# A change to a kernel

A Trainium2 kernel in raw Bass. Each change is traced through the code before it is run; then its result is given, and at the end why.

## The inputs

From the reference program:

~~~python
D_MODEL = 1024
BATCH = 1
SEQ = 512
DEPTH = 1
D_MIX = D_MODEL
D_HGRN = D_MIX // 2
HGRN_HEAD_DIM = 128
HGRN_HEADS = D_HGRN // HGRN_HEAD_DIM
HGRN_CHUNK = 64
D_ATTN = D_MIX - D_HGRN
ATTN_HEAD_DIM = 64
ATTN_HEADS = D_ATTN // ATTN_HEAD_DIM
DILATED_PATTERNS = ((128, 1), (512, 4), (2048, 16))
D_IN_PROJ = 4 * D_HGRN + 3 * D_ATTN
N_EXPERTS = 32
TOP_K = 4
D_EXPERT = D_MODEL
SWIGLU_ALPHA = 1.702
SWIGLU_LIMIT = 7.0
MOE_BLOCK = 128
NORM_EPS = 1e-6
kernel_name = 'hymba_hgrn2_dilated_moe_block'
_drawn_inputs = setup_inputs
def setup_inputs(seed: int = 0) -> dict:
    key = jax.random.key(seed)
    ks = jax.random.split(key, 16)
    f32 = jnp.float32
    nrm = lambda k, shape, scale: jax.random.normal(k, shape, f32) * scale
    return {
        'x': jax.random.normal(ks[0], (BATCH, SEQ, D_MODEL), f32),
        'norm1_g': 1.0 + nrm(ks[1], (DEPTH, D_MODEL), 0.02),
        'w_in': nrm(ks[2], (DEPTH, D_MODEL, D_IN_PROJ), D_MODEL ** -0.5),
        'hgrn_lb_logits': nrm(ks[3], (DEPTH + 1, D_HGRN), 0.5),
        'hgrn_norm_g': 1.0 + nrm(ks[4], (DEPTH, D_HGRN), 0.02),
        'attn_norm_g': 1.0 + nrm(ks[5], (DEPTH, D_ATTN), 0.02),
        'w_out': nrm(ks[6], (DEPTH, D_MIX, D_MODEL), D_MIX ** -0.5),
        'norm2_g': 1.0 + nrm(ks[7], (DEPTH, D_MODEL), 0.02),
        'router_w': nrm(ks[8], (DEPTH, D_MODEL, N_EXPERTS), D_MODEL ** -0.5),
        'router_b': nrm(ks[9], (DEPTH, N_EXPERTS), 0.01),
        'w_up': nrm(ks[10], (DEPTH, N_EXPERTS, D_MODEL, 2 * D_EXPERT), D_MODEL ** -0.5),
        'b_up': nrm(ks[11], (DEPTH, N_EXPERTS, 2 * D_EXPERT), 0.01),
        'w_down': nrm(ks[12], (DEPTH, N_EXPERTS, D_EXPERT, D_MODEL), D_EXPERT ** -0.5),
        'b_down': nrm(ks[13], (DEPTH, N_EXPERTS, D_MODEL), 0.01),
        'final_norm_g': 1.0 + nrm(ks[14], (D_MODEL,), 0.02),
    }
def setup_inputs(seed=0):
    import zlib
    import numpy as np
    out = dict(_drawn_inputs(seed))
    spreads = {}
    factors = {'hgrn_norm_g': 3.163, 'b_up': 8.0, 'b_down': 8.0, 'final_norm_g': 2.872}
    for name, (base, spread) in spreads.items():
        noise = np.random.default_rng([zlib.crc32(name.encode()), seed]).standard_normal(out[name].shape)
        drawn = base * np.exp(spread * noise) if base else spread * noise
        out[name] = __import__('jax').numpy.asarray(drawn.astype(out[name].dtype))
    for name, factor in factors.items():
        out[name] = (out[name] * factor).astype(out[name].dtype)
    return out
~~~

## The kernel

This version passes the check below. Parts that the changes do not touch are left out, as marked.

~~~python
import math
from contextlib import ExitStack
import numpy as np
import concourse.bass as bass
from concourse import mybir
F32 = mybir.dt.float32
F32R = mybir.dt.float32r
I32 = mybir.dt.int32
ALU = mybir.AluOpType
ACT = mybir.ActivationFunctionType
AX = mybir.AxisListType
P = 128
SEQ = 512
TT = SEQ // P
D = 1024
DK = D // P
HALF = D // 2
# ... lines 18 to 22 left out
NE = 32
TOPK = 4
NF = 2 * D
# ... lines 26 to 34 left out
UPC = DK
DNC = DK // 2
# ... lines 37 to 40 left out
def shape_constants():
    p = np.arange(P)[:, None]
    f = np.arange(P)[None, :]
    cols = {}
    cols["ident"] = (p == f) * 1.0
    cols["ones"] = np.ones((P, P))
    cols["before"] = (p < f) * 1.0
    cols["iota"] = np.broadcast_to(f, (P, P)) * 1.0
    blocks = []
    for delta in range(TT - 1, -1, -1):
        d = P * delta + p - f
        count = np.zeros((P, P))
        for window, dil in PATTERNS:
            count += (d >= 0) & (d % dil == 0) & (d // dil <= window // dil)
        blocks.append(np.where(count > 0, np.log(np.maximum(count, 1)) * DH ** 0.5, NEG))
    cols["pairs"] = np.concatenate(blocks, 1)
    cols["chunk_causal"] = ((p // CH == f // CH) & (p <= f)) * 1.0
    cols["chunk_go"] = np.broadcast_to((np.arange(SEQ) % CH != 0)[None, :], (P, SEQ)) * 1.0
    cols["tile_go"] = np.broadcast_to((np.arange(TT * NE) % NE != 0)[None, :], (P, TT * NE)) * 1.0
    cols["free"] = np.concatenate([p >= 2, np.where(p < 2, p, 0)], 1) * 1.0
    cols["tok"] = P * np.arange(TT)[None, :] + p - SEQ
    cols["tok_one"] = np.stack([cols["tok"], np.ones((P, TT))], 2).reshape(P, 2 * TT)
    cols["minus_p"] = -1.0 * p
    cols["dump_row"] = np.concatenate([SEQ + p, 0 * p], 1)
    cols["expert_row"] = (p % NE == np.arange(NE + 2)[None, :]) * 1.0
    cols["item"] = np.broadcast_to(np.arange(MAXX)[None, :], (P, MAXX)) * 1.0
    at, where = 0, {}
    for name, a in cols.items():
        where[name] = (at, at + a.shape[1])
        at += a.shape[1]
    return np.concatenate(list(cols.values()), 1).astype(np.float32), where
def hybrid_moe_block(nc, x, norm1_g, w_in, lb_logits, hgrn_g, attn_g, w_out, norm2_g, router_w,
# ... lines 73 to 77 left out
    normed_dram = nc.dram_tensor("normed_rows", (SEQ + P, D), F32, kind="Internal").ap()
    acc_dram = nc.dram_tensor("residual_rows", (SEQ + P, D), F32, kind="Internal").ap()
    ctx = ExitStack()
    with ctx:
        sems = {}
        def S(name):
            if name not in sems:
                sems[name] = ctx.enter_context(nc.semaphore(name))
            return sems[name]
        top = [16512]
        def at(name, shape, dt=F32):
            size = int(np.prod(shape[1:])) * 4
# ... lines 90 to 94 left out
        def cst(name):
            a, b = where[name]
            return C[:, a:b]
        ident, ones = cst("ident"), cst("ones")
        fm0 = top[0]
        bias_hl = at("bias_hl", [64, NF + D], F32R)
        pos_t = at("pos_t", [P, TT, NE + 2])
        vals_t = at("vals_t", [P, TT, NE + 2, 2])
        row_t = at("row_t", [P, NE + 2], I32)
        gate_t = at("gate_t", [P, NE + 2])
# ... lines 105 to 109 left out
        def over(name, shape, offset, dt=F32):
            return nc.alloc_sbuf_tensor_at(name, shape, dt, offset=offset)
        X = at("x_rows", [P, TT, D])
        ht0 = top[0]
        HT = at("h_T", [P, DK, SEQ])
        wb0 = top[0]
        Wb = at("w_buf", [P, 2, DK, 512])
# ... lines 117 to 122 left out
        v0 = top[0]
# ... lines 124 to 127 left out
        oa0 = top[0]
        OA = at("attn_rows", [P, TT, HALF])
        rw_sb = at("router_w_sb", [P, DK, NE])
        hg0 = top[0]
# ... lines 132 to 144 left out
        HX = over("h_high", [P, DK, SEQ], ht0, F32R)
        HL = over("h_low", [P, DK, SEQ], shared, F32R)
        WPH = over("w_in_high", [P, 4, DK, P], wb0, F32R)
        WPL = over("w_in_low", [P, 4, DK, P], wb0 + 16384, F32R)
        WPR = over("w_in_raw", [P, 2, DK, P], oa0)
        XN = over("x_scaled", [P, TT, D], fk0)
        junk = over("x_sq", [P, D], g0)
        ZR = over("zero_rows", [P, D], hg0)
        E = over("scores", [P, 2, 1280], fk0)
        PTs = over("probs_T", [P, 2, 1280], fk0 + 10240)
# ... lines 155 to 165 stand in the diff
        slot_at = [(hg0 if n < 6 else fk0 - 6 * 8192 if n < 9 else fk0 - RAW * 8192) + n * 8192 for n in range(RAW)]
        raw = [over(f"w_raw{n}", [P, NF], slot_at[n]) for n in range(RAW)]
        wl = [over(f"w_low{n}", [P, NF], slot_at[n], F32R) for n in range(RAW)]
        assert fk0 + 3 * 8192 <= g0
        wh = over("w_high", [P, SPL, NF], g0, F32R)
        assert g0 + SPL * 8192 <= hg0
        top[0] = shared
        XG = at("gathered", [P, D])
        xh = at("x_high", [P, DK, P], F32R)
        xl = at("x_low", [P, DK, P], F32R)
        gl0 = top[0]
        GL = at("glu", [P, D])
        LN = at("lin", [P, D])
        SG = at("sig", [P, D])
        ah = at("a_high", [P, DK, P], F32R)
        al0 = top[0]
        al = at("a_low", [P, DK, P], F32R)
        y0 = top[0]
        Y = at("y_rows", [P, D])
# ... lines 185 to 193 left out
        assert top[0] <= fk0 - 3 * 8192
        SEL = over("slot_sel", [P, TT, P], y0)
        FU = over("up_fold", [P, NF], gl0 + 4096, F32R)
        FY = over("down_fold", [P, D], y0, F32R)
        FM = over("fold", [P, P], fm0, F32R)
        items = over("item_work", [P, 2, MAXX, NE], gl0 + 4096)
        itw = over("block_work", [P, 1 + 2 * TT, NE], gl0 + 8192)
        itf2 = over("item_small", [P, MAXX], gl0 + 8192 + 1536)
        TA = over("turn_sel", [P, TOPK, TT, P], gl0 + 4096)
        TB = over("turn_vals", [P, TOPK, TT, NE, 2], gl0)
        TW = over("turn_work", [P, TOPK, TT, NE], al0)
        TP = over("turn_pos_work", [P, TOPK, TT, NE], al0 + 2048)
        order_work = over("order_work", [P, 6 * NE], al0)
        XF = over("final_rows", [P, TT, D], shared)
        GF = over("final_g_rows", [P, D], shared + 16384)
        YF = over("final_out", [P, TT, D], shared + 16384 + 4096)
        PS = ctx.enter_context(nc.psum_tensor("psum", [P, 8, 512], F32))
# ... lines 211 to 222 left out
        rtmp = small[:, 192:224]
# ... lines 224 to 232 left out
        jobs = [("vec",)] + [("hT", k) for k in range(DK)]
# ... lines 234 to 287 left out
        T = PS[:, 6:8, :].rearrange("p b (k m) -> p (b k) m", m=P)
        Tflat = PS[:, 6:8, :].rearrange("p b f -> p (b f)")
# ... lines 290 to 293 left out
        t_full, t_free = S("t_full"), S("t_free")
        sel_ready, idxg_ready, idxs_ready = S("sel_ready"), S("idxg_ready"), S("idxs_ready")
        slot_ready, turns_ready = S("slot_ready"), S("turns_ready")
        gathered, acc_added, blocks_added = S("gathered"), S("acc_added"), S("blocks_added")
        xh_ready, ah_ready, bsu_ready, bsd_ready = S("xh_ready"), S("ah_ready"), S("bsu_ready"), S("bsd_ready")
# ... lines 299 to 301 left out
        order_ready, ids_ready = S("order_ready"), S("ids_ready")
# ... lines 303 to 314 left out
        FIRST = Chunks(0, 0, 0)
        SECOND = Chunks(0, 0, UPC)
        END = Chunks(0, 0, UPC + NC * (NE - 1))
        THIRD = Chunks(0, 0, UPC + NC)
        LAST = Chunks(0, 0, UPC + NC * (NE - 2))
        def big_chunks(i):
            return Chunks(i, 2 * NC, UPC + 2 * NC)
        def small_chunks(i):
# ... lines 323 to 333 stand in the diff
        @block.sync
        def _(sp):
            xv = x.rearrange("(t p) d -> p t d", p=P)
            for i in range(TT):
# ... lines 338 to 345 left out
            for c in range(4 * len(GORDER)):
                if c == 2:
                    sp.wait_ge(S("zero_rows"), 1)
                    sp.dma_start(acc_dram[SEQ:SEQ + P, :], ZR[:, :]).then_inc(S("zeros_out"), 16)
                    sp.dma_start(normed_dram[SEQ:SEQ + P, :], ZR[:, :]).then_inc(S("zeros_out"), 16)
                if c == 6:
                    for n in range(2):
                        sp.dma_start(bias_raw[n * NE:(n + 1) * NE, 0:NF], b_up).then_inc(S("bias_in"), 16)
                        sp.dma_start(bias_raw[n * NE:(n + 1) * NE, NF:NF + D], b_down).then_inc(S("bias_in"), 16)
# ... lines 355 to 366 left out
            def load(q, n, m, e):
# ... lines 368 to 370 left out
                if kind == "up":
                    src = w_up[bass.ds(e, 1), c * P:(c + 1) * P, :].rearrange("e p n -> p (e n)")
                    dst = raw[q.slot(m, RAW)][:, :]
                else:
                    src = w_down[bass.ds(e, 1), 2 * c * P:2 * (c + 1) * P, :].rearrange("e (p t) n -> p (e t n)", t=2)
# ... lines 376 to 383 left out
            for n in range(6):
                load(FIRST, n, n, 0)
            sp.wait_ge(S("attn_read"), AH)
            sp.dma_start(G2[:, :], norm2_g.to_broadcast([P, D])).then_inc(S("g2_in"), 16)
            load(FIRST, 6, 6, 0)
            load(FIRST, 7, 7, 0)
            load(SECOND, 0, 0, 1)
            accv = acc_dram[0:SEQ, :].rearrange("(t p) d -> p t d", p=P)
            norv = normed_dram[0:SEQ, :].rearrange("(t p) d -> p t d", p=P)
            for i in range(TT):
                for n in range(2):
                    freed(sp, "x2", i, n)
# ... lines 396 to 402 stand in the diff
            def expert_at(n):
                return sp.value_load(ID[0:1, bass.ds(n, 1)], min_val=0, max_val=NE - 1)
            sp.wait_ge(ids_ready, 1)
            e2 = expert_at(2)
# ... lines 407 to 416 left out
            with sp.Fori(0, MAXX) as j:
                with sp.If(nx > j):
                    ex = sp.value_load(CNT[0:1, bass.ds(j + MAXX, 1)], min_val=0, max_val=NE - 1)
                    step(over_chunks(j), ex, ex)
            sp.wait_ge(blocks_added, nx + (NE + 1))
            sp.dma_start(GF[:, :], final_g.rearrange("(o d) -> o d", o=1).to_broadcast([P, D])).then_inc(S("gf_in"), 16)
# ... lines 423 to 428 left out
            sp.wait_ge(S("stored"), 16 * TT)
        @block.gpsimd
        def _(pool):
            pool.memset(warm[:, 0:1], 1.0).then_inc(S("warm"), 1)
            pool.memset(ZR[:, :], 0.0).then_inc(S("zero_rows"), 1)
            def gather(g, col, x_before, rows=P):
                if x_before is not None:
                    pool.wait_ge(gathered, g * 16)
                    pool.wait_ge(t_full, x_before + 1)
                pool.sem_inc(S("rows_wanted"), 1)
                pool.tensor_copy(IDXG[:, 0:1], row_t[:, bass.ds(col, 1)]).then_inc(idxg_ready, 1)
                pool.wait_ge(idxg_ready, g + 1)
                pool.sem_inc(S("gathers_begun"), 1)
                pool.indirect_dma_start(XG[0:rows, :], None, normed_dram, bass.IndirectOffsetOnAxis(IDXG[0:rows, 0:1], 0)
                                        ).then_inc(gathered, 16)
            def scatter(q, col, rows=P):
                pool.tensor_copy(IDXS[:, 0:1], row_t[:, bass.ds(col, 1)]).then_inc(idxs_ready, 1)
                pool.wait_ge(y_ready, q + 1)
                pool.wait_ge(idxs_ready, q + 1)
                pool.sem_inc(S("scatters_begun"), 1)
                pool.indirect_dma_start(acc_dram, bass.IndirectOffsetOnAxis(IDXS[0:rows, 0:1], 0), Y[0:rows, :], None,
                                        compute_op=ALU.add).then_inc(acc_added, 16)
                pool.wait_ge(acc_added, (q + 1) * 16)
                pool.sem_inc(blocks_added, 1)
            def expert_at(n):
                return pool.value_load(ID[0:1, bass.ds(n, 1)], min_val=0, max_val=NE)
            pool.wait_ge(S("zeros_out"), 32)
            pool.wait_ge(S("acc_out"), 16 * TT)
# ... lines 457 to 466 stand in the diff
            gather(2, expert_at(2), X1, PH)
            gather(3, expert_at(3), use_x(2))
            scatter(0, 0)
            gather(4, expert_at(4), use_x(3), PH)
            with pool.Fori(0, PAIRS) as i:
                scatter(i * 2 + 1, expert_at(i * 2 + 1))
                gather(i * 2 + 5, expert_at(i * 2 + 5), use_x(i * 2 + 4))
                scatter(i * 2 + 2, expert_at(i * 2 + 2), PH)
                gather(i * 2 + 6, expert_at(i * 2 + 6), use_x(i * 2 + 5), PH)
            scatter(NE - 3, expert_at(NE - 3))
            scatter(NE - 2, expert_at(NE - 2), PH)
            scatter(NE - 1, expert_at(NE - 1))
            pool.wait_ge(S("items_ready"), 1)
# ... lines 480 to 486 stand in the diff
        def root(act, r, mean):
            act.activation(r, mean, ACT.Sqrt).then_inc(S("root"), 1)
        def hgrn_exps(act, h):
            b = h % 2
            if h >= 2:
# ... lines 492 to 501 left out
        def _(act):
# ... lines 503 to 522 left out
            for k in range(DK):
# ... lines 524 to 596 left out
            def cast(q, n, m):
                act.wait_ge(raw_landed[q.slot(m, RAW)], (q.turn(m, RAW) + 1) * 16)
                if q.starts(m) >= SPL:
                    act.wait_ge(chunk_used, q.count(m, 1 - SPL))
                act.activation(wh[:, q.slot(m, SPL), :], raw[q.slot(m, RAW)][:, :], ACT.Copy).then_inc(wh_ready, 1)
            def x_high(use, rows=P):
                act.wait_ge(t_full, use + 1)
                act.activation(xh[:, :, 0:rows], T[:, :, 0:rows], ACT.Copy).then_inc(xh_ready, 1)
            def a_high(use, rows=P):
                act.wait_ge(t_full, use + 1)
                act.activation(ah[:, :, 0:rows], T[:, :, 0:rows], ACT.Copy, scale=1.0 / ALPHA).then_inc(ah_ready, 1)
# ... lines 608 to 625 left out
            def gated(q, column, rows=P):
                act.wait_ge(y_full, q + 1)
                act.wait_ge(blocks_added, q + 1)
                act.activation(Y[0:rows, :], Yflat[0:rows, :], ACT.Copy, scale=gate_t[0:rows, bass.ds(column, 1)]).then_inc(y_ready, 1)
            def expert_at(n):
                return act.value_load(ID[0:1, bass.ds(n, 1)], min_val=0, max_val=NE - 1)
            def bias_row(buf, row, done, cols=P):
                act.activation(buf[:, 0:cols], ones[0:64, 0:cols], ACT.Copy, scale=row).then_inc(done, 1)
            def of_expert(e):
                return cst("expert_row")[0:64, bass.ds(e, 1)]
            def of_place(n):
                return ES[:, bass.ds(n, 1)]
            def big_step(p, q, fold, y_col):
                for n in range(NC):
                    if n == 1:
                        up_low_rows(p - 1, q.count(UPC - 1 - NC, 1))
                    if n == 3:
                        x_high(use_x(p))
                        silu_half(fold)
                        bias_row(BSU, of_place(p), bsu_ready)
                    if n == 6:
                        gated(p - 2, y_col)
                    if n == 8:
                        a_high(use_a(p - 1), PH)
                        bias_row(BSD2, of_place(p - 1), bsd_ready, PH)
                    cast(q, n, n)
            def small_step(p, q, y_col, half_rows):
                for n in range(NC):
                    if n == 1:
                        silu(p - 1, q.count(UPC - 1 - NC, 1))
                    if n == 3:
                        x_high(use_x(p), PH)
# ... lines 658 to 667 left out
                    cast(q, n, n)
# ... lines 669 to 675 left out
            cast(FIRST, 0, 0)
            for i in range(TT):
                for n in range(2):
                    freed(act, "x2", i, n)
                    c = slice(n * 512, (n + 1) * 512)
                    act.activation(H2[:, i, c], X[:, i, c], ACT.Square, accum_out=ss2[:, i, n:n + 1]).then_inc(S("ss2"), 1)
                    if i and n == 0:
# ... lines 683 to 701 stand in the diff
            for n in range(SPL - 1, UPC):
                cast(FIRST, n, n)
            for n in range(NC):
                if n == 2:
                    bias_row(BSU, of_expert(1), bsu_ready)
                if n == 3:
                    act.wait_ge(chunk_used, FIRST.count(UPC - 1, 1))
                    x_high(X1)
                    silu(0, FIRST.count(UPC - 1, 1))
# ... lines 711 to 713 left out
                cast(SECOND, n, n)
            act.wait_ge(ids_ready, 1)
            small_step(2, THIRD, 0, False)
            with act.Fori(0, PAIRS) as i:
                big_step(i * 2 + 3, big_chunks(i), i, expert_at(i * 2 + 1))
                small_step(i * 2 + 4, small_chunks(i), expert_at(i * 2 + 2), True)
            big_step(NE - 1, LAST, PAIRS, expert_at(NE - 3))
            e30, e31 = expert_at(NE - 2), expert_at(NE - 1)
            cast(END, UPC, 0)
            silu(NE - 1, END.count(UPC - 1 - NC, 1))
            for n in range(UPC + 1, NC):
                cast(END, n, n - UPC)
# ... lines 726 to 732 left out
            with act.Fori(0, MAXX) as j:
                with act.If(nx > j):
                    q = over_chunks(j)
                    ex = act.value_load(CNT[0:1, bass.ds(j + MAXX, 1)], min_val=0, max_val=NE - 1)
                    bias_row(BSU, of_expert(ex), bsu_ready)
                    bias_row(BSD, of_expert(ex), bsd_ready)
                    x_high(j * 3 + (OVER + 1))
                    for n in range(UPC):
                        cast(q, n, n)
                    silu(j + NE, q.count(UPC - 1, 1))
                    a_high(j * 3 + (OVER + 2))
                    for n in range(UPC, NC):
                        cast(q, n, n)
# ... lines 746 to 752 left out
        def _(dve):
            link_count = [0]
            def link(ins):
                link_count[0] += 1
                ins.then_inc(S("dve_link"), 1)
                dve.wait_ge(S("dve_link"), link_count[0])
# ... lines 759 to 772 left out
            refined(r1, ss1, rtmp[:, 0:TT]).then_inc(S("r1"), 1)
# ... lines 774 to 920 left out
            for h in range(AH):
# ... lines 922 to 936 left out
                if h == AH - 1:
                    link(refined(ra[:, 0:EARLY], ssa[:, 0:EARLY], rtmp[:, 0:EARLY]))
# ... lines 939 to 949 left out
            link(refined(ra[:, EARLY:], ssa[:, EARLY:], rtmp[:, EARLY:AH * TT]))
# ... lines 951 to 955 left out
            def row_mean(i):
                dve.wait_ge(S("ss2"), 2 * i + 2)
                link(dve.tensor_scalar(mean2[:, i:i + 1], ss2[:, i, 0:1], ss2[:, i, 1:2], None, ALU.add))
                mean_eps(mean2[:, i:i + 1], mean2[:, i:i + 1], D)
            def row_root(i):
                link(refined(r2[:, i:i + 1], mean2[:, i:i + 1], rtmp[:, 0:1]))
            def normed(i):
                dve.scalar_tensor_tensor(H2[:, i, :], X[:, i, :], r2[:, i:i + 1], G2[:, :], ALU.mult, ALU.mult).then_inc(S("h2_rows"), 1)
# ... lines 964 to 969 left out
            def choose(t):
                tile = slice(t * NE, (t + 1) * NE)
                logit, fourth, allowed, same = LG[:, 0, tile], top8[:, t, TOPK - 1:TOPK], rt[:, 0, t:t + 1], rtmp[:, 8:8 + TOPK]
# ... lines 973 to 979 left out
                link(dve.tensor_tensor_scan(LG[:, 4, tile], ones[:, 0:NE], LG[:, 3, tile], 0.0, ALU.mult, ALU.add))
# ... lines 981 to 983 left out
            def split(q, m):
                dve.wait_ge(wh_ready, q.count(m, 1))
                dve.tensor_tensor(wl[q.slot(m, RAW)][:, :], raw[q.slot(m, RAW)][:, :],
                                  wh[:, q.slot(m, SPL), :].bitcast(F32), ALU.subtract).then_inc(wl_ready, 1)
            dve.wait_ge(S("rb_in"), 16)
            dve.wait_ge(S("g2_in"), 16)
            for i in range(TT):
# ... lines 991 to 997 left out
                    router_half(i)
                row_mean(i)
                if i:
                    choose(i - 1)
# ... lines 1002 to 1009 stand in the diff
            dve.wait_ge(S("selected"), TT)
            link(dve.scalar_tensor_tensor(LG[:, 5, :], bank("pos")[:, 0:TT * NE], 1.0, LG[:, 2, :], ALU.add, ALU.mult))
            for i in range(TT):
                dve.tensor_scalar(SEL[:, i, :], cst("iota"), LG[:, 5, i * NE:i * NE + 1], -1.0, ALU.subtract, ALU.is_equal
                                  ).then_inc(sel_ready, 1)
# ... lines 1015 to 1025 stand in the diff
            def gates():
                dve.wait_ge(S("lg_exp"), 1)
                link(dve.tensor_tensor(LG[:, 1, :], LG[:, 1, :], LG[:, 2, :], ALU.mult))
                link(dve.tensor_reduce(rt[:, 1, :], lgv(1), AX.X, ALU.add))
# ... lines 1030 to 1035 stand in the diff
                link(dve.tensor_reduce(key_col, diag[0:NE, :], AX.X, ALU.add))
                link(dve.tensor_scalar(diag[0:NE, 2:NE], key_row[0:NE, 2:NE], key_col, None, ALU.is_gt))
                link(dve.tensor_reduce(rank, diag[0:NE, 2:NE], AX.X, ALU.add))
                link(dve.tensor_scalar(is_small, rank, float(SMALLS), cst("free")[0:NE, 0:1], ALU.is_ge, ALU.mult))
                link(dve.tensor_scalar(place, rank, 2.0, 3.0, ALU.mult, ALU.add))
                link(dve.scalar_tensor_tensor(place, is_small, -float(2 * SMALLS + 1), place, ALU.mult, ALU.add))
                link(dve.tensor_scalar(place, place, cst("free")[0:NE, 0:1], cst("free")[0:NE, 1:2], ALU.mult, ALU.add))
                link(dve.tensor_scalar(perm[0:NE, :], cst("iota")[0:NE, 0:NE + 1], place, None, ALU.is_equal))
                dve.tensor_scalar(diag[0:NE, :], ident[0:NE, 0:NE], is_small, None, ALU.mult).then_inc(order_ready, 1)
                link(dve.tensor_scalar(BSU2[:, PH:P], ones[0:64, 0:PH], 0.0, None, ALU.mult))
                link(dve.tensor_scalar(BSD2[:, PH:P], ones[0:64, 0:PH], 0.0, None, ALU.mult))
                link(dve.tensor_copy(FM[PH:P, 0:PH], ident[PH:P, PH:P]))
                link(dve.tensor_copy(FM[PH:P, PH:P], ident[PH:P, 0:PH]))
            def ordered():
                dve.wait_ge(S("order_full"), 1)
                link(dve.memset(ID[:, NE:NE + 1], NE))
                link(dve.tensor_copy(ES[:, :], Yflat[0:64, 64:64 + NE + 1]))
                link(dve.tensor_copy(small_row[:, :], Yflat[:, 128:128 + NE]))
                dve.tensor_scalar(ID[:, 0:NE], Yflat[:, 0:NE], float(SEQ), None, ALU.add).then_inc(ids_ready, 1)
            def overflow_items():
# ... lines 1056 to 1061 left out
                link(dve.tensor_tensor_scan(last, ones[:, 0:NE], ext, 0.0, ALU.mult, ALU.add))
                before, ends = items[:, 0, :, :], items[:, 1, :, :]
                lasts = last.unsqueeze(1).broadcast_to([P, MAXX, NE])
                link(dve.tensor_tensor(before, lasts, spread(cst("item"), NE), ALU.is_le))
# ... lines 1066 to 1068 left out
                link(dve.scalar_tensor_tensor(block_off[:, :], block_off[:, :], -1.0, cst("item"), ALU.add, ALU.subtract))
                link(dve.tensor_scalar(block_off[:, :], block_off[:, :], -float(P), None, ALU.mult))
                experts = cst("iota")[:, 0:NE].unsqueeze(1).broadcast_to([P, MAXX, NE])
# ... lines 1072 to 1082 left out
                link(dve.tensor_tensor(vals_t[:, :, 0:NE, 0:1].rearrange("p t e o -> p t (e o)"), spread(cst("tok"), NE), place_of, ALU.subtract))
# ... lines 1084 to 1086 left out
            def make_sel(col, offset=None):
                for i in range(TT):
                    p_col = pos_t[:, i, bass.ds(col, 1)]
                    if offset is None:
                        ins = dve.tensor_scalar(SEL[:, i, :], cst("iota"), p_col, None, ALU.is_equal)
                    else:
                        ins = dve.tensor_scalar(SEL[:, i, :], cst("iota"), p_col, offset, ALU.subtract, ALU.is_equal)
                    ins.then_inc(sel_ready, 1)
            def slot_rows(use, col):
                dve.wait_ge(t_full, use + 1)
                dve.tensor_tensor(row_t[:, bass.ds(col, 1)], Tflat[:, 0:1], cst("dump_row")[:, 0:1], ALU.add
                                  ).then_inc(slot_ready, 1)
                dve.tensor_copy(gate_t[:, bass.ds(col, 1)], Tflat[:, 1:2]).then_inc(t_free, 1)
            def turn_values():
                sel, pos = LG[:, 2, :], LG[:, 7, :]
                link(dve.tensor_scalar(pos, LG[:, 5, :], -1.0, None, ALU.add))
                link(dve.tensor_tensor_scan(LG[:, 4, :], cst("tile_go"), sel, 0.0, ALU.mult, ALU.add))
                link(dve.tensor_tensor(LG[:, 4, :], LG[:, 4, :], sel, ALU.mult))
                grid = TW.rearrange("p k t e -> p k (t e)")
                turn = cst("iota")[:, 1:1 + TOPK].unsqueeze(2).broadcast_to([P, TOPK, TT * NE])
# ... lines 1107 to 1115 left out
            def turn_sels():
                dve.tensor_tensor(TA.rearrange("p k t m -> p (k t) m"), cst("iota").unsqueeze(1).broadcast_to([P, TOPK * TT, P]),
                                  spread(turn_pos, P), ALU.is_equal).then_inc(S("turn_sels"), 1)
            def turn_rows():
                dve.wait_ge(t_full, TURNS + 1)
# ... lines 1121 to 1127 stand in the diff
                dve.tensor_tensor(xl[:, :, :].rearrange("p k m -> p (k m)"), Tflat,
                                  xh[:, :, :].rearrange("p k m -> p (k m)").bitcast(F32), ALU.subtract).then_inc(t_free, 1)
            def x_low_half(g):
                dve.wait_ge(xh_ready, g + 1)
                dve.tensor_tensor(xh[:, :, PH:P], T[:, :, 0:PH], xh[:, :, 0:PH].bitcast(F32), ALU.subtract).then_inc(t_free, 1)
            def a_low(q):
                dve.wait_ge(ah_ready, q + 1)
                dve.scalar_tensor_tensor(al[:, :, :].rearrange("p k m -> p (k m)"), Tflat, 1.0 / ALPHA,
                                         ah[:, :, :].rearrange("p k m -> p (k m)").bitcast(F32), ALU.mult, ALU.subtract
                                         ).then_inc(t_free, 1)
            def a_low_half(q):
                dve.wait_ge(ah_ready, q + 1)
                dve.scalar_tensor_tensor(ah[:, :, PH:P], T[:, :, 0:PH], 1.0 / ALPHA, ah[:, :, 0:PH].bitcast(F32),
                                         ALU.mult, ALU.subtract).then_inc(t_free, 1)
            def bias_row(buf, row, done, cols=P):
                dve.tensor_scalar(buf[:, 0:cols], ones[0:64, 0:cols], row, None, ALU.mult).then_inc(done, 1)
            def of_expert(e):
                return cst("expert_row")[0:64, bass.ds(e, 1)]
            def swiglu(q, rows=P):
                dve.wait_ge(lin_ready, q + 1)
                dve.tensor_scalar(LN[0:rows, :], LN[0:rows, :], LIMIT + 1.0, 1.0 - LIMIT, ALU.min, ALU.max).then_inc(lin_clipped, 1)
                dve.wait_ge(u_free, q + 1)
                dve.wait_ge(lin_clipped, q + 1)
                dve.scalar_tensor_tensor(GL[0:rows, :], SG[0:rows, :], SILU_LIMIT, LN[0:rows, :], ALU.min, ALU.mult).then_inc(a_ready, 1)
            def big_step(p, q):
                for n in range(NC):
                    if n == 3:
                        x_low(p)
                        swiglu(p - 1, PH)
                    if n == 8:
                        a_low_half(p - 1)
                    split(q, n)
            def small_step(p, q):
                for n in range(NC):
                    if n == 1:
                        swiglu(p - 1)
                    if n == 3:
                        x_low_half(p)
# ... lines 1166 to 1180 stand in the diff
            turn_sels()
            split(FIRST, 5)
            turn_rows()
            split(FIRST, 6)
            split(FIRST, 7)
            for n in range(NC):
# ... lines 1187 to 1196 stand in the diff
            small_step(2, THIRD)
            with dve.Fori(0, PAIRS) as i:
                big_step(i * 2 + 3, big_chunks(i))
                small_step(i * 2 + 4, small_chunks(i))
            big_step(NE - 1, LAST)
            split(END, 0)
            swiglu(NE - 1)
            for n in range(1, DNC):
                split(END, n)
# ... lines 1206 to 1208 left out
            with dve.Fori(0, MAXX) as j:
                with dve.If(nx > j):
                    ex = dve.value_load(CNT[0:1, bass.ds(j + MAXX, 1)], min_val=0, max_val=NE - 1)
                    q = over_chunks(j)
                    dve.wait_ge(blocks_added, j + NE + 1)
                    make_sel(ex, block_off[:, bass.ds(j, 1)])
                    slot_rows(j * 3 + OVER, 0)
                    x_low(j + NE)
                    for n in range(UPC):
                        split(q, n)
                    swiglu(j + NE)
                    a_low(j + NE)
                    for n in range(UPC, NC):
                        split(q, n)
            dve.wait_ge(S("gf_in"), 16)
            for i in range(TT):
                dve.wait_ge(S("ssf"), i + 1)
                mean_eps(ss1[:, i:i + 1], ss1[:, i:i + 1], D)
                link(refined(r1[:, i:i + 1], ss1[:, i:i + 1], rtmp[:, 0:1]))
# ... lines 1228 to 1230 left out
        def _(pe):
# ... lines 1232 to 1243 left out
            for k in range(DK):
# ... lines 1245 to 1252 left out
            def project(g, j):
                c = 4 * GORDER.index(g) + j
                rows = g in ("v", "av")
                pe.wait_ge(S("w_in_low"), c - j + 4 if rows else c + 1)
                o = begin(g, j)
                for k in range(DK):
                    if c == 0:
                        freed(pe, "hT", k)
                    for h_part, w_part in ((HL, WPH), (HX, WPH), (HX, WPL)):
                        if rows:
# ... lines 1263 to 1300 left out
            def hgrn_outputs(h):
# ... lines 1302 to 1305 left out
                for i in range(TT):
                    pe.matmul(o[:, i, :], A[:, b, i, :], V[:, i, h * P:(h + 1) * P], start=(i == 0), stop=False,
                              skip_group_check=True)
                for c in range(1, NCH):
                    r = slice(c % 4 * CH, (c % 4 + 1) * CH)
                    ins = pe.matmul(o[r, c // 4, :], QB[:, b, c * CH:(c + 1) * CH], ST[:, c, :], start=False, stop=(c == NCH - 1),
                                    skip_group_check=True)
# ... lines 1313 to 1379 left out
            def attn_share(i, n):
                o = begin("x2", i, n)
                for k in range(HH, DK):
                    ins = pe.matmul(o, HT[:, k, i * P:(i + 1) * P], Wb[:, n, k, :], start=(k == HH), stop=(k == DK - 1))
# ... lines 1384 to 1391 left out
            def logits(i):
# ... lines 1393 to 1395 left out
                for k in range(DK):
                    ins = pe.matmul(o, H2T[:, i % 2, k, :], rw_sb[:, k, :], start=(k == 0), stop=(k == DK - 1))
                ins.then_inc(full_sem("lg", i), 1)
            def places(t):
# ... lines 1400 to 1403 left out
                pe.matmul(counts_of[:, t, :], cst("before"), sel, start=(t == 0), stop=False, skip_group_check=True)
                ins = pe.matmul(counts_of[:, t + 1:, :], ones, sel.unsqueeze(1).broadcast_to([P, TT - t, NE]), start=False,
                                stop=(t == TT - 1), skip_group_check=True)
# ... lines 1407 to 1425 left out
            def select(n, use, col):
                pe.wait_ge(sel_ready, n * TT + TT)
                pe.wait_ge(t_free, use)
                for i in range(TT):
                    ins = pe.matmul(Tflat[:, 0:2], SEL[:, i, :], vals_t[:, i, bass.ds(col, 1), :].rearrange("p a b -> p (a b)"),
                                    start=(i == 0), stop=(i == TT - 1))
                ins.then_inc(t_full, 1)
            def turns():
                pe.wait_ge(S("turn_sels"), 1)
                pe.wait_ge(t_free, TURNS)
                for i in range(TT):
                    for k in range(TOPK):
                        ins = pe.matmul(Tflat[:, 0:2 * NE], TA[:, k, i, :], TB[:, k, i, :, :].rearrange("p e o -> p (e o)"),
                                        start=(i + k == 0), stop=(i + k == TT + TOPK - 2))
                ins.then_inc(t_full, 1)
            def order():
                pe.wait_ge(order_ready, 1)
                pe.matmul(Yflat[:, 0:NE], cst("tok")[0:NE, 0:1].broadcast_to([NE, P]), perm[0:NE, 0:NE], start=True, stop=True)
                pe.matmul(Yflat[0:64, 64:64 + NE + 1], twice[0:NE, :], perm[0:NE, :], start=True, stop=True)
                pe.matmul(Yflat[:, 128:128 + NE], ones[0:NE, :], diag[0:NE, :], start=True, stop=True).then_inc(S("order_full"), 1)
            def x_transposed(g, use, rows=P):
                pe.wait_ge(gathered, (g + 1) * 16)
                pe.wait_ge(t_free, use)
                if rows < P:
                    pe.sem_inc(S("half_turns"), 1)
                for k in range(DK):
                    ins = pe.transpose(T[:, k, 0:rows], XG[0:rows, k * P:(k + 1) * P], ident[0:rows, 0:rows])
                ins.then_inc(t_full, 1)
            def a_transposed(q, use, rows=P):
                pe.wait_ge(a_ready, q + 1)
                pe.wait_ge(t_free, use)
                if rows < P:
                    pe.sem_inc(S("half_turns"), 1)
                for k in range(DK):
                    at_k = k // 2 * 2 * P + k % 2
                    ins = pe.transpose(T[:, k, 0:rows], GL[0:rows, at_k:at_k + 2 * P - 1:2], ident[0:rows, 0:rows])
                ins.then_inc(t_full, 1)
# ... lines 1463 to 1472 left out
            def up(p, sel=None):
                pe.wait_ge(bsu_ready, p + 1)
                pe.wait_ge(t_free, use_x(p) + 1)
# ... lines 1476 to 1487 left out
            def up_fold(fold):
                pe.wait_ge(u_half, fold + 1)
                for j in range(4):
                    ins = pe.matmul(U[:, j, :], FM[PH:P, :], FU[PH:P, j * 512:(j + 1) * 512], start=False, stop=True, skip_group_check=True)
                ins.then_inc(u_folded, 1)
            def down(p, a_use):
                pe.wait_ge(t_free, a_use + 1)
                if not isinstance(p, int) or p:
                    pe.wait_ge(y_ready, p)
            def down_chunk(q, m, c):
                pe.wait_ge(wl_ready, q.count(m, 1))
                s = q.slot(m, SPL)
                for t in range(2):
                    k, w = 2 * c + t, slice(t * D, (t + 1) * D)
                    ins = products(Yp, passes(ah[:, k, :], al[:, k, :], wh[:, s, w], wl[q.slot(m, RAW)][:, w]), D, first=(k == 0))
# ... lines 1503 to 1512 left out
            def down_chunk_half(q, m, c):
                pe.wait_ge(wl_ready, q.count(m, 1))
                s = q.slot(m, SPL)
                for t in range(2):
                    k, w = 2 * c + t, slice(t * D, (t + 1) * D)
                    ins = products(Yp, half_passes(ah[:, k, :], wh[:, s, w], wl[q.slot(m, RAW)][:, w]), D, last=(k == DK - 1))
                ins.then_inc(chunk_used, 1)
            def down_fold(fold):
                pe.wait_ge(y_half, fold + 1)
# ... lines 1522 to 1537 stand in the diff
                for c in range(DNC):
                    if half_before:
                        down_chunk_half(q, UPC + c, c)
                    else:
                        down_chunk(q, UPC + c, c)
                    if c == 0 and more:
                        x_transposed(p + 1, use_x(p + 1), PH)
                if not half_before:
                    down_bias(p - 1)
            def small_step(p, q, fold, fold_before):
# ... lines 1548 to 1554 left out
                down(p - 1, use_a(p - 1))
                for c in range(DNC):
                    down_chunk(q, UPC + c, c)
                    if c == 0:
# ... lines 1559 to 1576 stand in the diff
                small_step(i * 2 + 4, small_chunks(i), i + 1, i)
            big_step(NE - 1, LAST, True, False)
            a_transposed(NE - 1, LAST_A)
            down_fold(PAIRS)
# ... lines 1581 to 1586 left out
            with pe.Fori(0, MAXX) as j:
                with pe.If(nx > j):
                    ex = pe.value_load(CNT[0:1, bass.ds(j + MAXX, 1)], min_val=0, max_val=NE - 1)
                    q = over_chunks(j)
                    select(j + 1, j * 3 + OVER, ex)
                    x_transposed(j + NE + 1, j * 3 + (OVER + 1))
                    pe.wait_ge(bsu_ready, j + NE + 1)
                    pe.wait_ge(t_free, j * 3 + (OVER + 2))
# ... lines 1595 to 1604 left out
def kernel(**inputs):
# ... lines 1606 to 1611 left out
    arrays = {name: np.ascontiguousarray(inputs[name]) for name in names}
    arrays["shape_constants"] = consts
    args = [nc.dram_tensor(name, a.shape, mybir.dt.from_np(a.dtype), kind="ExternalInput").ap() for name, a in arrays.items()]
    out = nc.dram_tensor("out", (1, SEQ, D), F32, kind="ExternalOutput").ap()
# ... lines 1616 to 1618 left out
~~~

## The check

Each version is built for the chip and then run in the instruction-level simulator with its race detector on. The run must end, and the outputs must be finite and agree with the reference within bounds. A version can fail by a data race, a semaphore race, a deadlock, NaN or inf, wrong values, a read of memory that it has not written, or a refusal by the build. The simulator fills memory that was never written with NaN and refuses most reads of bytes that still belong to an earlier tile.

## Change 1, to the kernel above

~~~diff
--- before.py
+++ after.py
@@ -155,11 +155,11 @@
         osq = over("attn_sq", [P, TT, DH], fk0 + 20480)
         assert fk0 + 20480 + 1024 <= g0
         H2T = HT[:, 0:HH, :].rearrange("p k s -> p (k s)").rearrange("p (b k m) -> p b k m", b=2, m=P)
-        H2 = over("h2_rows", [P, TT, D], v0)
-        G2 = over("g2_rows", [P, D], v0 + 16384)
+        H2 = over("h2_rows", [P, TT, D], v0 + 16384)
+        G2 = over("g2_rows", [P, D], v0 + 8192)
         bias_raw = over("bias_raw", [64, NF + D], hg0 + 30720)
         LG = over("router_work", [P, 8, TT * NE], oa0)
-        assert v0 + 20480 <= oa0 and oa0 + 8192 <= hg0
+        assert v0 + 32768 <= oa0 and oa0 + 8192 <= hg0
         top[0] = hg0
         end = top[0] + 47 * 1024
         assert end <= nc.sbuf_usable_end, (end, nc.sbuf_usable_end)
@@ -323,11 +323,11 @@
             return Chunks(i, 2 * NC, UPC + 3 * NC)
         def over_chunks(j):
             return Chunks(j, NC, NC * NE)
-        SEL0, X0, TURNS, X1 = range(4)
+        X0, TURNS, X1 = range(3)
         def use_a(e):
-            return e * 2 + 4
+            return e * 2 + 3
         def use_x(e):
-            return e * 2 + 1
+            return e * 2
         LAST_A = use_x(NE)
         OVER = LAST_A + 1
         block = ctx.enter_context(nc.Block())
@@ -396,7 +396,6 @@
                 sp.dma_start(accv[:, i, :], X[:, i, :]).then_inc(S("acc_out"), 16)
                 sp.wait_ge(S("h2_rows"), i + 1)
                 sp.dma_start(norv[:, i, :], H2[:, i, :]).then_inc(S(f"normed_out{i}"), 16)
-            sp.wait_ge(gathered, 16)
             for n in range(1, 4):
                 load(SECOND, n, n, 1)
             step(SECOND, 1, 0, first=4)
@@ -457,10 +456,8 @@
             for i in range(TT):
                 pool.wait_ge(S(f"normed_out{i}"), 16)
             pool.sem_inc(blocks_added, 1)
-            pool.wait_ge(slot_ready, 1)
+            pool.sem_inc(gathered, 16)
             pool.sem_inc(idxg_ready, 1)
-            pool.indirect_dma_start(XG[:, :], None, normed_dram, bass.IndirectOffsetOnAxis(row_t[:, 0:1], 0)).then_inc(gathered, 16)
-            pool.sem_inc(S("first_issued"), 1)
             pool.wait_ge(turns_ready, 1)
             gather(1, 1, X0)
             pool.wait_ge(ids_ready, 1)
@@ -480,7 +477,7 @@
             nx = pool.value_load(CNT[0:1, 0:1], min_val=0, max_val=MAXX)
             with pool.Fori(0, MAXX) as j:
                 with pool.If(nx > j):
-                    pool.wait_ge(slot_ready, j + 2)
+                    pool.wait_ge(slot_ready, j + 1)
                     pool.wait_ge(gathered, (j + (NE + 1)) * 16)
                     gather(j + NE + 1, 0, None)
                     scatter(j + NE, 0)
@@ -683,19 +680,18 @@
                         router_half(i - 1, 1)
                 act.wait_ge(S("mean_eps"), 4 + i)
                 root(act, r2[:, i:i + 1], mean2[:, i:i + 1])
-                if i == TT - 2:
-                    for t in range(2):
-                        act.wait_ge(S(f"normed_out{t}"), 16)
+                if i == 0:
                     cast(FIRST, 1, 1)
             router_half(TT - 1, 1)
             act.activation(warm[:, 3:4], warm[:, 0:1], ACT.Exp).then_inc(S("tables"), 1)
+            act.wait_ge(S("h2_rows"), TT)
+            cast(FIRST, 2, 2)
             act.wait_ge(S("lg_shifted"), 1)
             act.activation(LG[:, 1, :], LG[:, 1, :], ACT.Exp).then_inc(S("lg_exp"), 1)
-            for t in range(2, TT):
+            x_high(X0)
+            for t in range(TT):
                 act.wait_ge(S(f"normed_out{t}"), 16)
-            cast(FIRST, 2, 2)
             cast(FIRST, 3, 3)
-            x_high(X0)
             cast(FIRST, 4, 4)
             act.activation(warm[:, 2:3], warm[:, 0:1], ACT.Silu).then_inc(S("tables"), 1)
             act.wait_ge(S("turn_values"), 1)
@@ -1002,8 +998,8 @@
                 row_root(i)
                 if i < TT - 1:
                     normed(i)
-                if i == 1:
-                    split(FIRST, 0)
+                if i < 2:
+                    split(FIRST, i)
             choose(TT - 1)
             normed(TT - 1)
             full(dve, "pos")
@@ -1015,11 +1011,6 @@
             largest = top8[:, :, 0:1].broadcast_to([P, TT, NE])
             dve.tensor_tensor(lgv(1), lgv(0), largest, ALU.subtract).then_inc(S("lg_shifted"), 1)
             link(dve.tensor_copy(counts, bank("pos")[:, TT * NE:TT * NE + NE]))
-            def first_rows():
-                dve.wait_ge(t_full, SEL0 + 1)
-                link(dve.tensor_scalar(rtmp[:, 16:17], Tflat[:, 1:2], cst("minus_p"), cst("dump_row")[:, 0:1], ALU.mult, ALU.add))
-                dve.tensor_tensor(row_t[:, 0:1], Tflat[:, 0:1], rtmp[:, 16:17], ALU.add).then_inc(slot_ready, 1)
-                dve.tensor_copy(gate_t[:, 0:1], Tflat[:, 1:2]).then_inc(t_free, 1)
             def slot_values():
                 link(dve.tensor_scalar(pos_t[:, :, 0:NE], lgv(5), -1.0, None, ALU.add))
                 link(dve.tensor_tensor(vals_t[:, :, 0:NE, 0:1].rearrange("p t e o -> p t (e o)"), spread(cst("tok"), NE), pos_t[:, :, 0:NE], ALU.subtract))
@@ -1030,6 +1021,7 @@
                 link(dve.reciprocal(rt[:, 1, :], rt[:, 1, :]))
                 link(dve.tensor_tensor(vals_t[:, :, 0:NE, 1:2].rearrange("p t e o -> p t (e o)"), lgv(1), spread(rt[:, 1, :], NE), ALU.mult))
             def order_experts():
+                dve.wait_ge(S("acc_out"), 16 * TT)
                 link(dve.scalar_tensor_tensor(key_row, counts, float(NE), cst("iota")[:, 0:NE], ALU.mult, ALU.subtract))
                 link(dve.tensor_copy(twice[0:NE, :].rearrange("p (a e) -> p a e", a=2), ident[0:NE, 0:NE].unsqueeze(1).broadcast_to([NE, 2, NE])))
                 link(dve.tensor_tensor(diag[0:NE, :], key_row[0:NE, :], ident[0:NE, 0:NE], ALU.mult))
@@ -1121,7 +1113,7 @@
                 rows = Tflat[:, 0:2 * NE].rearrange("p (e two) -> p e two", two=2)
                 dump = cst("dump_row")[:, 0:1]
                 dve.tensor_copy(row_t[:, NE:NE + 2], dump.broadcast_to([P, 2]))
-                dve.tensor_scalar(row_t[:, 1:NE], rows[:, 1:NE, 0], dump, None, ALU.add).then_inc(turns_ready, 1)
+                dve.tensor_scalar(row_t[:, 0:NE], rows[:, 0:NE, 0], dump, None, ALU.add).then_inc(turns_ready, 1)
                 dve.tensor_copy(gate_t[:, 0:NE], rows[:, 0:NE, 1]).then_inc(t_free, 1)
             def x_low(g):
                 dve.wait_ge(xh_ready, g + 1)
@@ -1166,15 +1158,13 @@
                     if n == 8:
                         a_low(p - 1)
                     split(q, n)
-            first_rows()
+            order_experts()
             bias_row(BSU, of_expert(0), bsu_ready)
             slot_values()
-            dve.wait_ge(S("first_issued"), 1)
-            split(FIRST, 1)
             split(FIRST, 2)
             x_low(0)
+            ordered()
             split(FIRST, 3)
-            dve.wait_ge(S("acc_out"), 16 * TT)
             gates()
             turn_values()
             split(FIRST, 4)
@@ -1187,10 +1177,6 @@
                 if n == 3:
                     x_low(1)
                     swiglu(0)
-                if n == 4:
-                    order_experts()
-                if n == 7:
-                    ordered()
                 if n == 8:
                     a_low(0)
                 split(SECOND, n)
@@ -1522,16 +1508,12 @@
                 for j in range(2):
                     ins = pe.matmul(Yp[:, j, :], FM[PH:P, :], FY[PH:P, j * 512:(j + 1) * 512], start=False, stop=True, skip_group_check=True)
                 ins.then_inc(y_full, 1)
-            def big_step(p, q, half_before, more=True, sort=False):
+            def big_step(p, q, half_before, more=True):
                 up(p)
                 for c in range(UPC):
                     up_chunk(q, c)
                     if c == 1:
                         a_transposed(p - 1, use_a(p - 1), PH if half_before else P)
-                    if c == 5 and sort:
-                        order()
-                if sort:
-                    pe.wait_ge(ids_ready, 1)
                 down(p - 1, use_a(p - 1))
                 if half_before:
                     down_bias_half(p - 1)
@@ -1559,18 +1541,21 @@
                         up_fold(fold)
                         x_transposed(p + 1, use_x(p + 1))
                 down_bias(p - 1)
-            pe.wait_ge(sel_ready, TT)
             for i in range(TT):
-                ins = pe.matmul(Tflat[:, 0:2], SEL[:, i, :], cst("tok_one")[:, 2 * i:2 * i + 2], start=(i == 0), stop=(i == TT - 1))
+                pe.wait_ge(sel_ready, i + 1)
+                pe.wait_ge(S("h2_rows"), i + 1)
+                for k in range(DK):
+                    ins = pe.matmul(T[:, k, :], H2[:, i, k * P:(k + 1) * P], SEL[:, i, :], start=(i == 0 and k % 4 == 0),
+                                    stop=(i == TT - 1), skip_group_check=True)
             ins.then_inc(t_full, 1)
-            x_transposed(0, X0)
+            order()
             up(0)
             for c in range(UPC):
                 up_chunk(FIRST, c)
                 if c == 4:
                     turns()
             x_transposed(1, X1)
-            big_step(1, SECOND, False, sort=True)
+            big_step(1, SECOND, False)
             small_step(2, THIRD, 0, None)
             with pe.Fori(0, PAIRS) as i:
                 big_step(i * 2 + 3, big_chunks(i), True)
~~~

### Trace

1. The hunks in order.
 - Layout: `H2` moves to `v0+16384`, `G2` to `v0+8192`.
 - Numbering: SEL0 goes; `X0,TURNS,X1 = 0,1,2`, `use_a=2e+3`, `use_x=2e`.
 - SP: the wait on `gathered` before the SECOND loads 1..3 goes.
 - Pool: the first indirect gather into XG becomes `sem_inc(gathered, 16)`; the overflow wait becomes `slot_ready >= j+1`.
 - ACT: `cast(FIRST,1)` moves to i==0, `cast(FIRST,2)` goes behind `h2_rows`, and `x_high(X0)` stands before the `normed_out` waits.
 - DVE: `first_rows` goes, `split(FIRST,1)` is earlier, `order_experts` and `ordered` move up, the `acc_out` wait moves into `order_experts`, and `row_t` column 0 comes from `turn_rows`.
 - PE: `H2 x SEL` matmuls write T (banks 6,7) in place of select and transpose; `order()` comes before `up(0)`.

2. Layout of wh. Casts 0..4 precede `range(SPL-1, UPC)`, so SPL is 6. Old cast 1 waited for normed tiles 0,1 and cast 2 for all four, so v0 fits g0+8192. New: slot 1 is v0..+8192, G2 lies in slot 2, H2 in slots 3,4, LG in slot 5. Does cast 1 hit live data? It stands after `freed(act,"x2",0,..)`, and x2 is behind all head work on PE. Cast 2 waits `h2_rows` TT, past the last G2 read. Cast 3 follows both `x_high(X0)`, so PE has finished reading H2, and the four `normed_out` waits. Safe on this layout.

3. G2 is loaded after `attn_read >= AH`. That same wait lets raw slot 7 (fk0+8192..16384) overwrite `PTs` at fk0+10240, so the probability products must be over by then, and with them the reads of attention values. The exact increment is left out; the printed uses are consistent.

4. Counts. t_full: 1 gathered T, 2 turns, 3 transposed block 1, 4 a of expert 0. `use_a(0)=3`, `use_x(2)=4`, `use_a(1)=5`, consistent. t_free: `x_low(0)` gives 1, `turn_rows` 2, `x_low(1)` 3; `turns()` waits 1, `x_transposed(1, X1)` waits 2, `up(0)` waits 1. gathered: 16 by sem_inc, then `gather(1)` waits 16 and gives 32, and PE waits 32 for g=1. idxg: sem_inc 1, `gather(1)` raises it to 2 and waits for 2. Overflow j=0 waits slot_ready 1, raised by the first `slot_rows`. All match.

5. Is there a cycle? DVE `order_experts` waits `acc_out` (issued by SP with no later dependence), then gives order_ready. PE has already given t_full 1, runs `order()` and gives order_full. ACT needs lg_shifted, which DVE gives earlier. `x_low(0)` waits xh_ready 1, then `ordered` waits order_full. PE `up(0)` then needs bsu_ready 1 and t_free 1. It all moves forward.

6. New T matmuls. `start` is set at i==0 for k=0 and k=4, the first of each 2 KiB bank; later ks find clear bits and overwrite, and i=1..3 accumulate. In the Trainium skill's PSUM page one first_mm clears the whole bank, and only one such matmul per bank is issued. Bank 7 is newly touched there: its router contents were copied to H2T before `logits(3)`, and sel_ready depends on the counts after that. Operands are fp32 on both sides. Each slot sums one token, so the values hold. Empty slots give zero rows with gate 0.

7. `row_t[:,0]`: `rows[:,0:NE,0]` plus the dump row, as for the other experts; `turns_ready` precedes `gather(1)`, and scatter 0 is later. `gate_t` column 0 was already covered by `gate_t[:,0:NE]`.

8. Order results in Yflat: the removed `wait ids_ready` before down is replaced through DVE order. `down(0)` waits t_free 4 from `a_low(0)`, which is after `ordered()`.

9. SP loads SECOND 1..3 into slots 9..11, just below fk0, the tail of Wb. SP has passed `freed(sp,"x2",3,1)` and `h2_rows` 4, so PE's x2 reads of Wb are over. The removed wait is not needed for those bytes.

10. The removed gather carried a further order. Old pool: `pool.wait_ge(S("acc_out"), 16*TT)`, gather, gathered, PE transpose, t_full, `x_high(X0)`. That put the write of xh behind the X stores. Does xh lie on X? After `top[0] = shared`, XG, xh, xl, GL, LN, SG, ah, al, Y follow at 4096 bytes each, so xh is at shared+4096. The definition of `shared` is left out, so space decides. Bytes before X: 16512 + about 7436 constants + 12288 bias_hl + 1904 tables, about 38.1K plus small tiles. From X: 65536 (X, HT, Wb), at least 24576 (fk0 to g0), 50176 (g0 to hg0 with v0=g0+8192), 48128 tail: 188416. The sum is about 226.6K of 229376. So `shared` cannot stand behind Wb with 61440 bytes up to fk0, nor a whole 16 KiB buffer before X; with fk0 at Wb's end, fk0-24576 is X+40960 and the 36864 bytes plus extras fit only from about X's start. Thus xh covers roughly `X[:,1,:]`. TB on gl0 would cover `X[:,3,:]`, which explains the old DVE `acc_out` wait before `turn_values`.

11. New chain to `x_high(X0)`: ACT waits t_full 1; PE's matmuls wait sel_ready and h2_rows; DVE's increments follow g2_in, ss2, selected. None waits `acc_out`. The one DVE wait is in `order_experts`, after the last sel_ready and h2_rows. ACT's `normed_out` waits come after `x_high`, and a normed store does not prove an earlier X store finished: by the Trainium skill's DMA page, completion is not FIFO per issuing engine. SP's `dma_start(accv[:, 1, :], X[:, 1, :])` reads bytes that ACT then writes as xh, with nothing ordering them. In time the store is probably long done, but the order is missing.

12. Is xl covered? `x_low(0)` follows `order_experts`, so it has its `acc_out` wait; TB too. Pool still waits `acc_out` before `gather(1)` writes XG. Only the ACT write lost its order.

13. Weighing: counts, PSUM groups and values hold. The one fault is the xh write against the X store, a read-before-write race independent of values. It rests on an inferred address for `shared`, which the byte budget supports strongly. The forecast is a data race reported at `x_high(X0)`.

Verdict before the run: it fails with a data race (chance of passing: 35 in 100).

### Result

The version failed with a data race.

~~~text
RaceCondition: Single-core race (core 0)
WRITE(x_high_126) without proper synchronization with prior op READ(x_rows_59) that updates acc_out to 32, but this WRITE only waited on acc_out >= 0. The prior op is SDMA packets on HWDGE queue of SP (qSPDynamicHW) engines 0,1,2,3,4,5,6,7,8,9,10,11,12,13,14,15 (#61 on engine 0).
Prior Instruction I-257 :  SP DMACopy wait:S[bank_free6]>=19 out=[dt.float32@residual_rows_set+131072:[[1024, 128], [1, 1024]]] in=[dt.float32@x_rows_59_set+1024:[[4096, 128], [1, 1024]]] queue=qSPDynamicHW mode=Copy oob_is_err=True cce_op=AluOpType.bypass single_packet=False ant_dge_precooked=True  update:S[acc_out]+=16
Current Instruction I-1624 : ACT Activation wait:S[t_full]>=1 out=[dt.float32r@x_high_126_set:[[1024, 128], [1, 1024]]] in=[dt.float32@psum_set+3072:[[4096, 128], [1, 1024]], 0, 1, 0] func=ActivationFunctionType.Copy  update:S[xh_ready]++1
~~~

## Trying a fix

Steps 10 and 11 of the trace found this fault. `READ(x_rows_59)` is SP's I-257, the store of `X[:, 1, :]` that takes `acc_out` to 32; `WRITE(x_high_126)` is I-1624, ACT's `x_high(X0)`, which waits only for `t_full>=1`. It needs `acc_out` at 64, since four stores share that semaphore.

~~~diff
--- before.py
+++ after.py
@@ -689,4 +689,5 @@
             act.wait_ge(S("lg_shifted"), 1)
             act.activation(LG[:, 1, :], LG[:, 1, :], ACT.Exp).then_inc(S("lg_exp"), 1)
+            act.wait_ge(S("acc_out"), 16 * TT)
             x_high(X0)
             for t in range(TT):
~~~

The wait puts the write of `xh`, and every later ACT write over X, behind all four stores. It cannot close a cycle: SP issues the last store before it waits for `h2_rows` 4, and nothing it needs comes after `x_high(X0)`. No count or address changes. DVE and Pool already wait for 64 before their own writes there. The remaining risk is a second fault in the left-out layout, such as the small tiles that `order_experts` now writes earlier. Chance of passing: 84 in 100.

The patched version stopped with an error in the simulator.

~~~text
RuntimeError: Attempt to update semaphore #138 gathered in software dma but it must start at 0 and instead its value is 16
~~~

### A second try, on top of the first

The run reports no race at `x_high(X0)`; the first fault appears cured, and another that it hid now shows. The message says that a software DMA found `gathered` at 16 where it must start at 0. The change replaced Pool's first gather by `pool.sem_inc(gathered, 16)`, so `gather(1, 1, X0)` is the first DMA on that semaphore and meets 16. The trace's step 4 counted the number alone. The increment must go, and each printed wait loses 16: gather g waits for g - 1 earlier ones, block g's transpose for g, and overflow item j for j + NE, since 32 gathers precede item 0. For g = 1 nothing is earlier, so that wait is skipped. An increment after the first gather would leave a DMA semaphore with a second writer.

~~~diff
--- before.py
+++ after.py
@@ -433,5 +433,6 @@
             def gather(g, col, x_before, rows=P):
                 if x_before is not None:
-                    pool.wait_ge(gathered, g * 16)
+                    if not isinstance(g, int) or g > 1:
+                        pool.wait_ge(gathered, (g - 1) * 16)
                     pool.wait_ge(t_full, x_before + 1)
                 pool.sem_inc(S("rows_wanted"), 1)
@@ -457,5 +458,4 @@
                 pool.wait_ge(S(f"normed_out{i}"), 16)
             pool.sem_inc(blocks_added, 1)
-            pool.sem_inc(gathered, 16)
             pool.sem_inc(idxg_ready, 1)
             pool.wait_ge(turns_ready, 1)
@@ -479,5 +479,5 @@
                 with pool.If(nx > j):
                     pool.wait_ge(slot_ready, j + 1)
-                    pool.wait_ge(gathered, (j + (NE + 1)) * 16)
+                    pool.wait_ge(gathered, (j + NE) * 16)
                     gather(j + NE + 1, 0, None)
                     scatter(j + NE, 0)
@@ -1432,5 +1432,5 @@
                 pe.matmul(Yflat[:, 128:128 + NE], ones[0:NE, :], diag[0:NE, :], start=True, stop=True).then_inc(S("order_full"), 1)
             def x_transposed(g, use, rows=P):
-                pe.wait_ge(gathered, (g + 1) * 16)
+                pe.wait_ge(gathered, g * 16)
                 pe.wait_ge(t_free, use)
                 if rows < P:
~~~

The first gather now finds `gathered` at 0, and only DMAs raise it. PE waits for 16 at block 1, and gather 2 for 16, so each wait still names the gathers it needs; the last is 512 before overflow item 0. No printed call transposes block 0. The risk is a left-out wait on `gathered` with the old count, or a further fault behind this stop, since the simulator halted at the first gather. Chance of passing: 80 in 100.

The patched version passed the check.

The run confirms both repairs together; the version was not run on a chip, and no hunk of the second patch was tested alone. The patch cures both faults. It gives up one overlap: `x_high(X0)` now waits for all four X stores, because one shared count cannot vouch for tile 1 by itself. The first try's "It needs `acc_out` at 64" holds for a wait on that semaphore; it is not the only order that would protect the read, as the hindsight shows. The removed first gather stays removed. DVE and Pool already have their own `acc_out` waits, so no other printed place needs one.

## Why change 1 failed

Two rules decide the case, both from the Trainium skill's DMA page. A DMA's own semaphore shows that it has finished only at the full completion count, and a wait on a semaphore that several stores in flight share needs their full sum. Before the change, Pool's `acc_out` wait and the gather behind it carried that order to ACT. ACT's four `normed_out` waits also stood before `x_high(X0)`, and the change moved them behind it.

A semaphore that a software DMA increments must be dedicated to that use and stand at 0 at its first DMA. In the passing kernel the first gather was itself the first to raise `gathered`. The `sem_inc` kept the total but broke the starting value, which no comparison of waits with totals shows.

On a chip the unordered pair is the same, and activation bytes could be stored as residual rows. The long compute chain makes that unlikely in time, and it was not run.

The trace in hindsight. The forecast was right about the first failure. Step 11 decided it, on the overlap inferred in step 10. Step 4's `gathered` totals hold, but its check stopped at totals: it did not ask whether a DMA semaphore may be raised before its first DMA. Step 11's remark that a normed store does not prove an earlier X store finished is too strong for its read, which is what matters here. Within one ring a later packet's write comes after an earlier packet's read. The normed store of a tile follows its X store on SP's queue with the same 128-partition shape, so its full completion also orders the read of X. The forecast stands, because `x_high(X0)` comes before those waits. Step 13's "The one fault is the xh write against the X store" is therefore false; there were two, and the race hid the second.

Recounted: 16512 + 7436 + 12288 + 1904 = 38140; 65536 + 24576 + 50176 + 48128 = 188416; together 226556 of 229376. The nine 4096-byte buffers plus 24576 give 61440.

Step 10 rested on the left-out definition of `shared` and on an unprinted `MAXX`, 16 in its 7436. The result settles its main doubt: `xh` does overlap tile 1. Step 2's layout, step 3's `attn_read` and step 6's bank 7 contents also lean on left-out lines.

To carry over. When a DMA-fed producer is replaced by on-chip compute, list every semaphore order that the removed chain carried to its consumers. Then check each consumer's destination for aliases with the source of a store still in flight. Do not stand in for a removed software DMA with a plain increment on its semaphore: renumber the waits, so that the semaphore's first DMA finds it at 0.
